# A change to a kernel

A Trainium2 kernel in raw Bass. Each change is traced through the code before it is run; then its result is given, and at the end why.

## The inputs

From the reference program:

~~~python
D_MODEL = 1024
BATCH = 1
SEQ = 512
DEPTH = 2
DEC_BATCH = 8
DEC_SEQ = 4
PAST_LEN = 256
PAGE_SIZE = 128
N_EVEN = (DEPTH + 1) // 2
N_ODD = DEPTH // 2
RET_HEADS = 4
RET_DK = 128
RET_DV = 128
RET_CHUNK = 128
RET_THETA = 10000.0
SG_GROUPS = 4
SG_CH = 128
SG_CHUNK = 128
RET_W = RET_HEADS * RET_DK
SG_W = SG_GROUPS * SG_CH
EVEN_IN = 4 * RET_W + 2 * SG_W
EVEN_OUT = RET_HEADS * RET_DV + SG_W
NSA_HEADS = 16
NSA_KV = 4
HEAD_DIM = D_MODEL // NSA_HEADS
NSA_REP = NSA_HEADS // NSA_KV
NSA_Q_W = NSA_HEADS * HEAD_DIM
NSA_KV_W = 6 * NSA_KV * HEAD_DIM
ODD_IN = NSA_Q_W + NSA_KV_W + 3 * NSA_HEADS
CMP_LEN = 32
CMP_STRIDE = 16
SEL_BLK = 64
SEL_TOPK = 16
SEL_QBLK = 64
WINDOW = 512
WIN_BLK = 128
ROPE_DIM = HEAD_DIM // 4
ROPE_THETA = 500000.0
ATTN_SCALE = HEAD_DIM ** -0.5
D_FF = ((8 * D_MODEL // 3 + 127) // 128) * 128
CONV_W = 3
EPS = 1e-6
NEG = -1e30
FORCE = 1e9
kernel_name = 'retnet_gmlp_nsa_convffn_hybrid_step'
~~~

The reference program's inputs, by name, type and shape:

~~~text
x_prompt: float32 [1, 512, 1024]
x_sample: float32 [8, 4, 1024]
state_ret: float32 [1, 8, 4, 128, 128]
cache_cmp: float32 [1, 20, 128, 2, 4, 64]
cache_sel: float32 [1, 20, 128, 2, 4, 64]
state_win: float32 [1, 8, 256, 2, 4, 64]
state_ffn: float32 [2, 8, 2, 5632]
page_table: int32 [8, 2]
norm_mix_pre: float32 [2, 1024]
norm_mix_post: float32 [2, 1024]
norm_ffn_pre: float32 [2, 1024]
norm_ffn_post: float32 [2, 1024]
e_w_in: float32 [1, 1024, 3072]
e_w_out: float32 [1, 1024, 1024]
e_sg_ln_g: float32 [1, 512]
e_sg_ln_b: float32 [1, 512]
e_sg_w: float32 [1, 4, 128, 128]
e_sg_b: float32 [1, 4, 128]
o_w_in: float32 [1, 1024, 2608]
o_w_out: float32 [1, 1024, 1024]
o_pe_k: float32 [1, 32, 64]
o_pe_v: float32 [1, 32, 64]
o_phi_k: float32 [1, 32, 64, 64]
o_phi_v: float32 [1, 32, 64, 64]
f_w_in: float32 [2, 1024, 5632]
f_conv_w: float32 [2, 3, 5632]
f_conv_b: float32 [2, 5632]
f_w_out: float32 [2, 2816, 1024]
~~~

## The kernel

This version passes the check below. Parts that the changes do not touch are left out, as marked.

~~~python
from contextlib import ExitStack
import numpy as np
import concourse.bass as bass
from concourse import mybir
F32 = mybir.dt.float32
F32R = mybir.dt.float32r
ALU = mybir.AluOpType
ACT = mybir.ActivationFunctionType
AX_X = mybir.AxisListType.X
P = 128
D = 1024
DC = D // P
SEQ, DB, DS = 512, 8, 4
NS = DB * DS
T = NS + SEQ
TH = T // 2
TQ = T // 4
NT = 1 + SEQ // P
RH, DK = 4, 128
FF = 2816
FH = FF // P // 2
G, R, HD = 4, 4, 64
PAST, PAGE = 256, 128
# ... lines 24 to 27 left out
NCS = (PAST + DS - 32) // 16 + 1
# ... lines 29 to 34 left out
UNIT = 2048
# ... lines 36 to 101 left out
        for half in range(2):
# ... lines 103 to 111 left out
UNITS = unit_plan()
FIRST_CHUNK = [sum(u[3] for u in UNITS[:n]) for n in range(len(UNITS) + 1)]
E_IN, E_OUT, F0 = 0, 12, 16
FFN_UNITS = 2 * (FH + DC)
O_IN = F0 + FFN_UNITS
O_OUT = O_IN + 11
F1 = O_OUT + 4
class Order:
    def __init__(self, eng, chain):
        self.eng, self.chain, self.count, self.last = eng, chain, {}, None
    def __call__(self, ins, sem=None):
        sem = self.chain if sem is None else sem
        self.count[id(sem)] = self.count.get(id(sem), 0) + 1
        ins.then_inc(sem, 1)
        self.last = (sem, self.count[id(sem)])
    def wait(self):
        self.eng.wait_ge(*self.last)
def build_program(nc, a, o):
    with ExitStack() as ctx:
# ... lines 131 to 135 left out
        place = {"at": 16512}
# ... lines 137 to 146 left out
        hH, hL = sb("hH", [P, DC, T], F32R), sb("hL", [P, DC, T], F32R)
        raw = sb("raw", [P, 2, UNIT])
        wH, wL = sb("wH", [P, 2, UNIT], F32R), sb("wL", [P, 2, UNIT], F32R)
        ident = sb("ident_sb", [P, P])
        spread = sb("spread_sb", [P, 4, P])
        mean_d, mean_k = sb("mean_d", [P, 32]), sb("mean_k", [P, 32])
# ... lines 153 to 160 left out
        aH, aL = sb("aH", [P, FH, T], F32R), sb("aL", [P, FH, T], F32R)
# ... lines 162 to 167 left out
        rows_in = sb("rows_in", [P, FH * P], at=top - FH * P * 4)
        rows_t = sb("rows_t", [P, FH, P], at=top - 2 * FH * P * 4)
        vct = sb("vct", [P, DB, 2, NCS], at=top - 2 * FH * P * 4 - DB * 2 * NCS * 4)
        rows_out = sb("rows_out", [64, FH * P])
        tail = sb("tail", [P, 2, 64])
# ... lines 173 to 179 stand in the diff
        silu_g, uT = sb("silu_g", [P, RH, T]), sb("uT", [P, RH, T])
        kN, qd, st = sb("kN", [P, RH, P]), sb("qd", [P, RH, P]), sb("st", [P, RH, P])
        decay, inner = sb("decay_sb", [P, RH, P]), sb("inner", [P, RH, P])
        sgb, wmT, sgw = sb("sgb", [P, 4, P]), sb("wmT", [P, 4, P]), sb("sgw", [P, 4, P])
# ... lines 184 to 189 left out
        decs, same_s, row_of_s = sb("decs", [NS, RH, NS]), sb("same_sb", [NS, NS]), sb("row_sb", [4, NS])
        lnt_at = place["at"]
        lnt, lng, lnb = sb("lnt", [P, 512]), sb("lng", [P, 512]), sb("lnb", [P, 512])
        tril = sb("tril", [P, P])
# ... lines 194 to 200 stand in the diff
        qds, inner_s = sb("qds", [P, RH, NS]), sb("inner_s", [NS, RH, NS])
        hsqs = [swp, cosE]
        place["at"] = R0
        xin = sb("xin", [P, NT, D])
        gin = sb("gin", [8, D])
        place["at"] = R0 + (DC + 2) * T * 4
# ... lines 207 to 212 left out
        qN, kvN, gN = sb("qN", [P, NT, D]), sb("kvN", [P, NT, 3 * 512]), sb("gN", [P, NT, 48])
# ... lines 214 to 220 left out
        qTj, ksT, kwT = sb("qTj", [P, R, SEQ]), sb("ksT", [P, 2, SEQ]), sb("kwT", [P, 2, SEQ])
        sm, pr, pT = sb("sm", [P, 2, SEQ]), sb("pr", [P, 2, SEQ]), sb("pT", [P, 2, SEQ])
# ... lines 223 to 240 left out
        gemm = [ctx.enter_context(nc.psum_tensor(f"gemm{n}", [P, 2, 512], F32)) for n in range(2)]
        misc = ctx.enter_context(nc.psum_tensor("misc", [P, 4, 512], F32))
        b4, b5, b6, b7 = (misc[:, n, :] for n in range(4))
# ... lines 244 to 248 left out
        raw_ready = [sem("raw_ready0"), sem("raw_ready1")]
        hi_ready, lo_ready = sem("hi_ready"), sem("lo_ready")
        gemm_done = sem("gemm_done")
        evacuated = [sem("evacuated0"), sem("evacuated1")]
        phase = sem("phase")
        h_hi, h_ready, ht_ready = sem("h_hi"), sem("h_ready"), sem("ht_ready")
        sq_ready, sq_used = sem("sq_ready"), sem("sq_used")
# ... lines 256 to 264 left out
        cmp_done, cmp_ev, vct_turned = sem("cmp_done"), sem("cmp_ev"), sem("vct_turned")
# ... lines 266 to 278 left out
        rows_land, rows_turned, rows_ev = sem("rows_land"), sem("rows_turned"), sem("rows_ev")
        prev_set, tap0, conv_done, gelu_done = sem("prev_set"), sem("tap0"), sem("conv_done"), sem("gelu_done")
        gated_ready, act_hi, act_ready = sem("gated_ready"), sem("act_hi"), sem("act_ready")
        tail_set, tail_turned, tail_ev, rows_stored = sem("tail_set"), sem("tail_turned"), sem("tail_ev"), sem("rows_stored")
# ... lines 283 to 286 left out
        qk_turned, qk_ev = sem("qk_turned"), sem("qk_ev")
        s_done, masked, exped, scaled, p_turned = sem("s_done"), sem("masked"), sem("exped"), sem("scaled"), sem("p_turned")
        p_ev, v_done = [sem("p_ev0"), sem("p_ev1")], sem("v_done")
        c_scored, c_sub, c_exped, c_ready, c_turned, c_ev = (sem("c_scored"), sem("c_sub"), sem("c_exped"), sem("c_ready"),
# ... lines 291 to 313 left out
        def sample_heads(z):
            j, g2, r2 = z // 4, (z // 2) % 2, z % 2
            c0 = 2 * (2 * j + g2)
            src = gemm[1][64 * g2:64 * g2 + 64, :, :].rearrange("p a (b j g r n) -> p (a b) j g r n", b=4, j=2, g=2, n=DS)
            def dst(h):
                return h[64 * r2:64 * r2 + 64, c0:c0 + 2, 0:NS].rearrange("p c (b n) -> p c b n", b=DB)
            return dst, src[:, :, j, g2, r2:r2 + 3:2, :].rearrange("p b c n -> p c b n")
# ... lines 321 to 326 stand in the diff
            if kind in ("even_in", "even_out", "odd_out"):
                w = {"even_in": a["e_w_in"], "even_out": a["e_w_out"], "odd_out": a["o_w_out"]}[kind][0]
                yield raw[:, s, :].rearrange("p (k n) -> p k n", k=DC), w[:, 256 * n:256 * n + 256].rearrange("(k p) n -> p k n", p=P)
            elif kind == "odd_in":
# ... lines 331 to 346 stand in the diff
                return t[:, u % 2, 0:FH * P]
            if kind == "odd_in" and n == 10:
                return t[:, u % 2, :].rearrange("p (k n) -> p k n", k=DC)[:, :, 0:48]
            return t[:, u % 2, :]
        landed, total = [], [0, 0]
        for u in range(len(UNITS)):
            total[u % 2] += 16 * (2 if UNITS[u][0] == "ffn_in" else 1)
            landed.append(total[u % 2])
        @block.sync
        def _(sp):
            sp.dma_start(ident[:, :], a["ident"]).then_inc(x_in, 16)
# ... lines 358 to 374 stand in the diff
            def turn(out, in_, sem_=None, k=P, base=0):
                ins = pe.transpose(out, in_, ident[base:base + k, base:base + k])
                if sem_ is not None:
                    order(ins, sem_)
                return ins
            def take_slot(c):
                if c >= 2:
                    pe.wait_ge(evacuated[c % 2], c // 2)
            def feature_chunk(u, j, nk, xh, xl, fill=None, ks=None, m=P, act_from=None, part_of=(0, None)):
                c = FIRST_CHUNK[u] + j
                width = P if nk == FH else 256
                if part_of[0] == 0:
                    take_slot(c)
                for n_k, k in list(enumerate(ks or range(nk)))[part_of[0]:part_of[1]]:
                    if fill is not None:
                        pe.wait_ge(h_ready, DC * fill + n_k + 1)
                    if act_from is not None:
                        pe.wait_ge(act_ready, act_from + k + 1)
                    at = k * width + (j * P if width == 256 else 0)
                    wh, wl = wH[:, u % 2, at:at + m], wL[:, u % 2, at:at + m]
                    for part, (w, x) in enumerate(((wh, xh), (wh, xl), (wl, xh))):
                        for n in range(2):
                            ins = pe.matmul(gemm[c % 2][0:m, n, 0:TH], w, x[:, k, n * TH:(n + 1) * TH],
                                            start=(n_k == 0 and part == 0), stop=(n_k == nk - 1 and part == 2))
                if part_of[1] is None:
                    order(ins, gemm_done)
            def token_chunk(u, t, width=256, fill=None):
# ... lines 402 to 404 left out
                for k in range(DC):
                    if fill is not None:
                        pe.wait_ge(h_ready, DC * fill + k + 1)
                    wh, wl = wH[:, u % 2, k * 256:k * 256 + width], wL[:, u % 2, k * 256:k * 256 + width]
                    xh, xl = hH[:, k, ts:ts + P], hL[:, k, ts:ts + P]
# ... lines 410 to 413 left out
            def unit(u):
                pe.wait_ge(lo_ready, u + 1)
            def square_sum(n, m, sq):
                pe.wait_ge(sq_ready, DC * n + m + 1)
                if m == 0 and n:
                    pe.wait_ge(root_ready, n)
                for q in range(4):
                    ins = pe.matmul(b4[32 * q:32 * q + 32, 0:TQ], mean_d[:, :], sq[m % 2][:, q * TQ:(q + 1) * TQ],
                                    start=(m == 0), stop=(m == DC - 1))
                order(ins, sq_used)
# ... lines 424 to 543 left out
            pe.wait_ge(evacuated[last % 2], last // 2 + 1)
# ... lines 545 to 585 left out
            def project_out(first, fill, n):
                for i in range(4):
                    unit(first + i)
                    for j in range(2):
                        if fill and 2 * i + j:
                            turn_pages(4 * i + 2 * j - 2)
                        feature_chunk(first + i, j, DC, hH, hL, fill if i == j == 0 else None, MIX_FIRST,
                                      part_of=(4 if fill and i == j == 0 else 0, None))
                        if 2 * i + j:
                            square_sum(n, 2 * i + j - 1, sqm)
                if fill:
                    turn_pages(DB * NPG - 2)
                square_sum(n, DC - 1, sqm)
# ... lines 599 to 651 stand in the diff
            compress(0, 4, 8)
            for m in range(DC):
                square_sum(2, m, sqm)
                compress(0, 8 + 3 * m, 11 + 3 * m)
# ... lines 656 to 661 left out
            def turn_rows():
                pe.wait_ge(o_ropes, 1)
                last = FIRST_CHUNK[O_IN + 2] - 1
                for c in (last - 1, last):
                    pe.wait_ge(evacuated[c % 2], c // 2 + 1)
# ... lines 667 to 678 left out
            for n in range(11):
                u = O_IN + n
                unit(u)
                if n == 10:
                    feature_chunk(u, 0, DC, hH, hL, m=48)
                    c = FIRST_CHUNK[u]
                    pe.wait_ge(evacuated[c % 2], c // 2 + 1)
# ... lines 686 to 702 left out
            def scores(n):
                j, qt, g2, r, br = attention_unit(n)
                half = slice(64 * g2, 64 * g2 + 64)
                keys = (qt + 1) * P
                if n >= 2:
                    pe.wait_ge(masked, n - 1)
                if n % 8 == 0:
                    if n:
                        pe.wait_ge(c_sub, n // 8)
                    for rr_ in range(R):
                        ins = pe.matmul(b6[:, rr_ * NCP:(rr_ + 1) * NCP], qTj[half, rr_, qt * P:(qt + 1) * P], kcP[half, j, :], start=True, stop=True)
                    order(ins, c_scored)
                order(pe.matmul(gemm[0][:, n % 2, 0:keys], qTj[half, r, qt * P:(qt + 1) * P], (ksT, kwT)[br][half, j, 0:keys],
                                start=True, stop=True), s_done)
            def turn_probs(n):
                _, qt, _, _, _ = attention_unit(n)
                pe.wait_ge(scaled, n + 1)
                if n >= 2:
                    pe.wait_ge(p_ev[n % 2], n // 2)
                for kt in range(qt + 1):
                    turn(gemm[1][:, n % 2, kt * P:(kt + 1) * P], pr[:, n % 2, kt * P:(kt + 1) * P], p_turned if kt == qt else None)
                if n % 8 == 0:
                    grp = n // 8
                    pe.wait_ge(c_ready, grp + 1)
                    if grp:
                        pe.wait_ge(c_ev, grp)
                    for r in range(R):
                        turn(b7[0:NCP, r * P:(r + 1) * P], cs[:, r, :], c_turned if r == R - 1 else None)
            def mix_values(n):
                j, qt, g2, r, br = attention_unit(n)
                g, grp = 2 * j + g2, n // 8
                pe.wait_ge(p_ev[n % 2], n // 2 + 1)
                if n % 8 == 0 and grp >= 2:
                    pe.wait_ge(o_lo, grp - 1)
                if n % 8 == 1:
                    pe.wait_ge(c_ev, grp + 1)
                out = misc[64 * (r % 2):64 * (r % 2) + 64, grp % 2, (r // 2) * P:(r // 2 + 1) * P]
                for kt in range(qt + 1):
                    ins = pe.matmul(out, kvN[:, 1 + kt, (2 * br + 3) * 256 + g * HD:(2 * br + 3) * 256 + (g + 1) * HD],
                                    pT[:, n % 2, kt * P:(kt + 1) * P], start=(br == 0 and kt == 0), stop=False)
# ... lines 743 to 769 stand in the diff
                for br in range(2):
                    n = 2 * b + br
                    if b:
                        pe.wait_ge(ks_ev, n - 1)
# ... lines 774 to 803 left out
            for b in range(DB):
# ... lines 805 to 819 left out
                for j in range(2):
                    at = (b % 4) * P + 64 * j
# ... lines 822 to 851 left out
        def _(act):
            order = Order(act, act_c)
            def activate(out, in_, func, sem_=None, **kw):
                order(act.activation(out, in_, func, **kw), sem_)
            def split_hi(u):
                if u >= LAST_UNIT:
                    return
                act.wait_ge(raw_ready[u % 2], landed[u])
                if u >= 2:
                    act.wait_ge(gemm_done, FIRST_CHUNK[u - 1])
                activate(unit_view(wH, u), unit_view(raw, u), ACT.Copy, hi_ready)
            def square(n, m, src, sq):
                if DC * n + m >= 2:
                    act.wait_ge(sq_used, DC * n + m - 1)
                activate(sq[m % 2], src, ACT.Square, sq_ready)
            def root(n):
                act.wait_ge(sq_used, DC * (n + 1))
# ... lines 869 to 871 left out
            def fill_hi(fill, k, src, first=0):
                if k == first and fill:
                    act.wait_ge(gemm_done, FIRST_CHUNK[FILL_AFTER[fill]])
# ... lines 875 to 879 left out
            def chunk_ready(c):
                act.wait_ge(gemm_done, c + 1)
# ... lines 882 to 936 left out
            def take_blocks(z):
                ps = gemm[1][:, 0, :] if z else b7
                act.wait_ge(cmp_done, z + 1)
                activate(pe_bias[:, z:z + 1], ps[:, 2 * DB * NCS:2 * DB * NCS + 1], ACT.Copy, bias_ev)
                act.wait_ge(bias_ev, z + 1)
                activate((kcs, vct)[z][:, :, :, :].rearrange("p b j m -> p j b m"),
                         ps[:, 0:2 * DB * NCS].rearrange("p (j b m) -> p j b m", j=2, b=DB), ACT.Identity, cmp_ev,
                         bias=pe_bias[:, z:z + 1])
            def project_out(first, n):
                for i in range(4):
                    split_hi(first + i + 1)
                    for j in range(2):
# ... lines 949 to 952 left out
                        act.wait_ge(evacuated[c % 2], c // 2 + 1)
# ... lines 954 to 957 left out
            def next_squares(n, post, sq):
                for m in range(DC):
                    act.wait_ge(x_ready, DC * post + m + 1)
                    square(n, m, xT[:, m, :], sq)
# ... lines 962 to 973 stand in the diff
                        U = up[e % 2]
                        for j in range(2):
                            c = FIRST_CHUNK[u] + j
                            ps = chunk_ready(c)
                            if j == 0 and e >= 2:
                                act.wait_ge(conv_done, 2 * e - 2)
                                act.wait_ge(tail_set, e - 1)
# ... lines 981 to 987 left out
                            w = rows_t[:, i, 32 * (2 * j + half):32 * (2 * j + half) + 32]
                            act.wait_ge(evacuated[c % 2], c // 2 + 1)
                            activate(conv[:, j, :], U[:, j, 0:CW], ACT.Identity, tap0, bias=w[:, 19:20], scale=w[:, 16:17])
                            if j == 0:
                                split_hi(u + 1)
# ... lines 993 to 1000 stand in the diff
                        if i == 0:
                            act.wait_ge(gemm_done, FIRST_CHUNK[first + half * (FH + DC)])
                        activate(aH[:, i, :], gated[:, :], ACT.Copy, act_hi)
                    for m in range(DC):
                        u = first + half * (FH + DC) + FH + m
# ... lines 1006 to 1009 left out
                        else:
                            act.wait_ge(evacuated[c % 2], c // 2 + 1)
# ... lines 1012 to 1015 left out
            def tail_out(e, i, half, layer):
                act.wait_ge(tail_turned, e + 1)
                if i == 0 and (half or layer):
                    act.wait_ge(rows_stored, 64 * (2 * layer + half))
                activate(rows_out[:, i * P:(i + 1) * P], b7[0:64, 0:P], ACT.Copy, tail_ev)
# ... lines 1021 to 1058 left out
            def exps(n):
                _, qt, _, _, _ = attention_unit(n)
                keys = (qt + 1) * P
                act.wait_ge(masked, n + 1)
                if n >= 2:
                    act.wait_ge(p_turned, n - 1)
                activate(pr[:, n % 2, 0:keys], sm[:, n % 2, 0:keys], ACT.Exp, exped, bias=negmax[:, n % 2:n % 2 + 1], scale=-1.0,
                         accum_out=rsum[:, n % 2:n % 2 + 1])
                if n % 8 == 0:
                    act.wait_ge(c_sub, n // 8 + 1)
                    activate(cs[:, :, :], cs[:, :, :], ACT.Exp, c_exped, scale=SCALE)
# ... lines 1070 to 1080 stand in the diff
                    if grp:
                        act.wait_ge(v_done, 8 * grp)
                    activate(cpT[:, :, :], b7[0:NCP, :].rearrange("p (r q) -> p r q", r=R), ACT.Copy, c_ev)
            def heads_hi(grp):
                j, qt, g2, _, _ = attention_unit(8 * grp)
# ... lines 1086 to 1107 stand in the diff
                    n = 2 * b + br
                    act.wait_ge(ks_turned, n + 1)
                    if b >= 2:
                        act.wait_ge(ss_done, n - 3)
                    activate(kTs[:, b % 2, br, :, 0:PAST], misc[:, br, :].rearrange("p (j t) -> p j t", j=2), ACT.Copy, ks_ev)
# ... lines 1113 to 1139 left out
            for z in range(8):
                dst, src = sample_heads(z)
# ... lines 1142 to 1156 left out
        def _(dve):
# ... lines 1158 to 1169 left out
            def fill_lo(fill, k, src, first=0):
                dve.wait_ge(h_hi, DC * fill + (k - first) % DC + 1)
# ... lines 1172 to 1232 left out
            def rope(c, what, j):
                rc = 2 * what + j
                dst, h = (qT, rc) if what < 2 else (kT, rc - 4)
                scale = 1.0 if what < 2 else DK ** -0.5
# ... lines 1237 to 1275 left out
            def sample_states(h):
                dve.wait_ge(s0_done, h + 1)
                for bb, bank in enumerate((b4, b5)):
                    part = s0[:, 4 * bb:4 * bb + 4, h % 2, :]
# ... lines 1280 to 1292 left out
            for n in range(12):
# ... lines 1294 to 1296 left out
                for j in range(UNITS[u][3]):
# ... lines 1298 to 1300 left out
                    elif what >= 10:
                        dve.wait_ge(gemm_done, c + 1)
                        order(dve.tensor_copy(svn[:, j, 256 * (what % 2):256 * (what % 2) + 256], gemm[c % 2][:, 0, 0:256]), evacuated[c % 2])
                    elif what in (8, 9):
                        m = 2 * (what - 8) + j
                        dve.wait_ge(gemm_done, c + 1)
# ... lines 1307 to 1324 left out
            dve.wait_ge(evacuated[last % 2], last // 2 + 1)
# ... lines 1326 to 1347 left out
            def ffn(layer):
                first = F0 if layer == 0 else F1
                for half in range(2):
# ... lines 1351 to 1371 left out
                    for m in range(DC):
                        u = first + half * (FH + DC) + FH + m
                        split_lo(u + 1)
                        if half:
                            c = FIRST_CHUNK[u]
                            dve.wait_ge(gemm_done, c + 1)
# ... lines 1378 to 1386 left out
            for n in range(11):
# ... lines 1388 to 1390 left out
                if what in (4, 6, 8, 0, 1, 2, 3):
                    last = FIRST_CHUNK[u + 1] - 1
                    dve.wait_ge(evacuated[last % 2], last // 2 + 1)
# ... lines 1394 to 1418 left out
            def mask(n):
                _, qt, _, _, _ = attention_unit(n)
                keys = (qt + 1) * P
                dve.wait_ge(s_done, n + 1)
                if n >= 2:
                    dve.wait_ge(exped, n - 1)
                order(dve.tensor_tensor_reduce(sm[:, n % 2, 0:keys], gemm[0][:, n % 2, 0:keys], causal[:, SEQ - keys:SEQ], -SCALE, BIG,
                                               ALU.add, ALU.min, negmax[:, n % 2:n % 2 + 1]), masked)
                if n % 8 == 0:
                    grp = n // 8
                    dve.wait_ge(c_scored, grp + 1)
                    if grp:
                        dve.wait_ge(c_turned, grp)
                    order(dve.tensor_tensor(cs[:, :, :], b6[:, 0:R * NCP].rearrange("p (r m) -> p r m", r=R),
                                            cmask[:, qt, :].unsqueeze(1).to_broadcast([P, R, NCP]), ALU.add))
                    order.wait()
                    order(dve.tensor_reduce(cmx[:, :], cs[:, :, :], AX_X, ALU.max))
                    order.wait()
                    order(dve.tensor_tensor(cs[:, :, :], cs[:, :, :], cmx[:, :].unsqueeze(2).to_broadcast([P, R, NCP]), ALU.subtract), c_sub)
            def scale(n):
                j, qt, g2, r, br = attention_unit(n)
                g = 2 * j + g2
                keys = (qt + 1) * P
                dve.wait_ge(exped, n + 1)
                order(dve.reciprocal(rscale[:, n % 2:n % 2 + 1], rsum[:, n % 2:n % 2 + 1]))
                order.wait()
                gate = gN[:, qt + 1, (br + 1) * 16 + g * R + r:(br + 1) * 16 + g * R + r + 1]
                order(dve.tensor_scalar(pr[:, n % 2, 0:keys], pr[:, n % 2, 0:keys], rscale[:, n % 2:n % 2 + 1], gate, ALU.mult, ALU.mult), scaled)
                if n % 8 == 0:
                    dve.wait_ge(c_exped, n // 8 + 1)
                    order(dve.tensor_reduce(crs[:, 0, :], cs[:, :, :], AX_X, ALU.add))
                    order.wait()
                    order(dve.tensor_tensor(cs[:, :, :], cs[:, :, :], cvalid[:, qt, :].unsqueeze(1).to_broadcast([P, R, NCP]), ALU.mult))
                    order(dve.reciprocal(crs[:, 1, :], crs[:, 0, :]))
                    order.wait()
# ... lines 1454 to 1467 stand in the diff
                c0 = 2 * (2 * j + g2)
                cols = slice(NS + qt * P, NS + (qt + 1) * P)
# ... lines 1470 to 1487 stand in the diff
            order(dve.tensor_reduce(csm[:, :], cpsum, AX_X, ALU.max))
            order.wait()
            order(dve.tensor_tensor(css[:, :, :], cpsum, csm[:, :].unsqueeze(2).to_broadcast([P, DB, NCS]), ALU.subtract), z_sub)
# ... lines 1491 to 1518 left out
            for z in range(8):
                dve.wait_ge(o_hi, 16 + 8)
                dst, src = sample_heads(z)
# ... lines 1522 to 1529 left out
        def _(pool):
# ... lines 1531 to 1534 left out
            for dst, src in ((spread[:, :, :], a["spread"].rearrange("p (q m) -> p q m", q=4)),
                             (gin[0:2, :], a["norm_mix_pre"]), (gin[2:4, :], a["norm_mix_post"]),
                             (gin[4:6, :], a["norm_ffn_pre"]), (gin[6:8, :], a["norm_ffn_post"])):
                pool.dma_start(dst, src).then_inc(loads, 16)
            order(pool.memset(pool_mark[:, :], 0.0), phase)
            for dst, src in ((decay[:, :, :], by4(a["decay"])), (decs[:, :, :], by4(a["decay_s"])),
# ... lines 1541 to 1546 left out
                pool.dma_start(dst, src).then_inc(e_in, 16)
# ... lines 1548 to 1577 left out
            def load_ffn_rows(layer):
                for q in range(4):
                    cols = slice(q * FH * P, (q + 1) * FH * P)
                    pool.dma_start(rows_in[32 * q:32 * q + 16, :], a["state_ffn"][layer].rearrange("b r f -> (b r) f")[:, cols]).then_inc(rows_land, 16)
                    pool.dma_start(rows_in[32 * q + 16:32 * q + 19, :], a["f_conv_w"][layer][:, cols]).then_inc(rows_land, 16)
                    pool.dma_start(rows_in[32 * q + 19:32 * q + 20, :], a["f_conv_b"][layer:layer + 1, cols]).then_inc(rows_land, 16)
            def ffn(layer):
                order(pool.memset(rows_in[:, :], 0.0))
                if layer == 0:
                    order.wait()
                    load_ffn_rows(layer)
                    pool.wait_ge(cmp_ev, 2)
# ... lines 1590 to 1595 left out
                pool.wait_ge(rows_ev, 3 * (layer + 1))
                first = F0 if layer == 0 else F1
                for half in range(2):
                    for i in range(FH):
# ... lines 1600 to 1607 left out
                        if e >= 2:
                            pool.wait_ge(tail_turned, e - 1)
                        for j in range(2):
                            c = FIRST_CHUNK[first + half * (FH + DC) + i] + j
                            pool.wait_ge(evacuated[c % 2], c // 2 + 1)
# ... lines 1613 to 1615 left out
                    pool.wait_ge(tail_ev, e + 1)
# ... lines 1617 to 1623 left out
            for dst, src in ((cosO[:, :, :], a["cos_odd"].rearrange("p (t d) -> p t d", t=NT)),
                             (sinO[:, :, :], a["sin_odd"].rearrange("p (t d) -> p t d", t=NT))):
                pool.dma_start(dst, src).then_inc(o_in, 16)
# ... lines 1627 to 1635 left out
            for dst, src in ((causal[:, :], a["causal"]), (cmask[:, :, :], by4(a["cmp_mask"])), (cvalid[:, :, :], by4(a["cmp_valid"]))):
                pool.dma_start(dst, src).then_inc(b_in, 16)
            pool.wait_ge(o_ropes, 7)
            for br, name in enumerate(("cmp_rows", "sel_rows", "win")):
                dst = o[f"{name}_prompt"][0, 0].rearrange("(t p) z g d -> p t (z g d)", p=P)
                pool.dma_start(dst, kvN[:, 1:NT, 512 * br:512 * br + 512]).then_inc(rows_out_done, 16)
                if br < 2:
                    dst = o[f"{name}_sample"][0].rearrange("b s z g d -> (b s) (z g d)")
                    pool.dma_start(dst, kvN[0:NS, 0, 512 * br:512 * br + 512]).then_inc(rows_out_done, 16)
                else:
                    for b in range(DB):
                        pool.dma_start(win_out[b, PAST:KS, :], kvN[DS * b:DS * (b + 1), 0, 512 * br:512 * br + 512]).then_inc(rows_out_done, 16)
# ... lines 1648 to 1655 left out
            for g in range(G):
                for r in range(R):
                    at = 32 * g + DS * r
                    pool.dma_start(gS[at:at + DS, :, :], scratch.rearrange("(b n) h e -> n h b e", b=DB)[:, g * R + r, :, :]).then_inc(gs_in, 16)
# ... lines 1660 to 1700 left out
LAST_UNIT = len(UNITS)
# ... lines 1702 to 1726 left out
~~~

## The check

Each version is built for the chip and then run in the instruction-level simulator with its race detector on. The run must end, and the outputs must be finite and agree with the reference within bounds. A version can fail by a data race, a semaphore race, a deadlock, NaN or inf, wrong values, a read of memory that it has not written, or a refusal by the build. The simulator fills memory that was never written with NaN and refuses most reads of bytes that still belong to an earlier tile. The race detector takes semaphore waits and drains, with what follows from them, as order. Queue order serves between TensorE's matmuls and transposes, except in the row-tile case below; on another engine it does not order a compute instruction's write after an earlier compute instruction's read, whatever the distance. It also counts as data races, when nothing orders them, two engines on one PSUM bank and 32-partition quadrant, reads included; two matmuls from different row tiles of one tiling mode into one bank and quadrant; and two Pool instructions in which different Q7 cores both read or both write the same 16 partitions, the cores being counted from each operand's start partition. A wait on an engine's compute instruction covers its earlier compute instructions. Most reads of SBUF or PSUM bytes last written under another tensor's name are refused, padding included.

## Change 1, to the kernel above

~~~diff
--- before.py
+++ after.py
@@ -173,7 +173,6 @@
         sqf = [conv[:, 0, 0:T], conv[:, 1, 0:T]]
         sqm_t = sb("sqm", [P, 2, T], at=R0 + DC * T * 4)
         sqm = [sqm_t[:, 0, :], sqm_t[:, 1, :]]
-        end_ffn = place["at"]
         place["at"] = R0
         qT, kT = sb("qT", [P, RH, T]), sb("kT", [P, RH, T])
         vN, svn = sb("vN", [P, NT, 512]), sb("svn", [P, NT, 512])
@@ -194,7 +193,6 @@
         lns = sb("lns", [P, 4, NT * 4])
         vB = sb("vB", [NS, DB, P])
         s0 = sb("s0", [P, DB, 2, P])
-        end_even = place["at"]
         place["at"] = lnt_at
         kNs = sb("kNs", [NS, RH, P])
         place["at"] = sin_at
@@ -321,6 +319,7 @@
         def attention_unit(n):
             grp, w = n // 8, n % 8
             return grp // 8, (grp % 8) // 2, grp % 2, w // 2, w % 2
+        FIRST_TURNS = [(0, z) for z in range(R + 2)] + [(1, R), (1, R + 1)]
         def unit_source(u):
             kind, layer, n, _ = UNITS[u]
             s = u % 2
@@ -331,16 +330,6 @@
                 width = 48 if n == 10 else 256
                 yield (raw[:, s, :].rearrange("p (k n) -> p k n", k=DC)[:, :, 0:width],
                        a["o_w_in"][0][:, 256 * n:256 * n + width].rearrange("(k p) n -> p k n", p=P))
-            elif kind == "ffn_in":
-                half, i = n
-                for ab in range(2):
-                    col = ab * FF + (half * FH + i) * P
-                    yield (raw[:, s, :].rearrange("p (k n) -> p k n", k=DC)[:, :, P * ab:P * ab + P],
-                           a["f_w_in"][layer][:, col:col + P].rearrange("(k p) n -> p k n", p=P))
-            else:
-                half, m = n
-                yield (raw[:, s, 0:FH * P].rearrange("p (k n) -> p k n", k=FH),
-                       a["f_w_out"][layer][half * FH * P:(half + 1) * FH * P, P * m:P * m + P].rearrange("(k p) n -> p k n", p=P))
         def unit_view(t, u):
             kind, _, n, _ = UNITS[u]
             if kind == "ffn_out":
@@ -358,17 +347,45 @@
             sp.dma_start(xin[0:NS, 0, :], a["x_sample"].rearrange("b s d -> (b s) d")).then_inc(x_in, 16)
             for n in range(2):
                 sp.dma_start(xin[:, 1 + 2 * n:3 + 2 * n, :], a["x_prompt"][0][256 * n:256 * n + 256, :].rearrange("(t p) d -> p t d", p=P)).then_inc(x_in, 16)
-            for u in range(LAST_UNIT):
+            def load_unit(u):
+                if u >= 2:
+                    sp.wait_ge(lo_ready, u - 1)
+                for dst, src in unit_source(u):
+                    sp.dma_start(dst, src).then_inc(raw_ready[u % 2], 16)
+            def load_ffn(layer):
+                for half in range(2):
+                    u0 = (F0 if layer == 0 else F1) + half * (FH + DC)
+                    w_in = a["f_w_in"][layer].rearrange("(k p) (c n) -> p k c n", p=P, n=P)
+                    w_out = a["f_w_out"][layer][half * FH * P:(half + 1) * FH * P, :].rearrange("(k p) (m n) -> p k m n", p=P, n=P)
+                    def load_in(slot, i):
+                        for ab in range(2):
+                            sp.dma_start(raw[:, slot, :].rearrange("p (k n) -> p k n", k=DC)[:, :, P * ab:P * ab + P],
+                                         w_in[:, :, i + (ab * 2 * FH + half * FH), :]).then_inc(raw_ready[slot], 16)
+                    with sp.Fori(0, FH // 2) as t:
+                        for z in range(2):
+                            sp.wait_ge(lo_ready, t * 2 + (u0 + z - 1))
+                            load_in((u0 + z) % 2, t * 2 + z)
+                    u1 = u0 + FH
+                    sp.wait_ge(lo_ready, u1 - 2)
+                    load_in((u1 - 1) % 2, FH - 1)
+                    with sp.Fori(0, DC // 2) as t:
+                        for z in range(2):
+                            slot = (u1 + z) % 2
+                            sp.wait_ge(lo_ready, t * 2 + (u1 + z - 1))
+                            sp.dma_start(raw[:, slot, 0:FH * P].rearrange("p (k n) -> p k n", k=FH),
+                                         w_out[:, :, t * 2 + z, :]).then_inc(raw_ready[slot], 16)
+            for u in range(F0):
                 if u == E_OUT + 3:
                     sp.wait_ge(phi_clear, 2)
                     for z, phi in enumerate((phiK, phiV)):
                         name = ("o_phi_k", "o_phi_v")[z]
                         for g in range(2):
                             sp.dma_start(phi[64 * g:64 * g + 64, :, 64 * g:64 * g + 64], a[name][0].rearrange("l d e -> d l e")).then_inc(phi_in, 16)
-                if u >= 2:
-                    sp.wait_ge(lo_ready, u - 1)
-                for dst, src in unit_source(u):
-                    sp.dma_start(dst, src).then_inc(raw_ready[u % 2], 16)
+                load_unit(u)
+            load_ffn(0)
+            for u in range(O_IN, F1):
+                load_unit(u)
+            load_ffn(1)
         @block.tensor
         def _(pe):
             order = Order(pe, pe_c)
@@ -599,53 +616,80 @@
                 if fill:
                     compress(0, 0, 4)
                 spread_rstd(n)
-            def rows_in_turned(layer, i0=0, i1=FH):
+            def rows_in_turned(layer):
                 pe.wait_ge(rows_land, ROWS_LAND * (layer + 1))
-                for i in range(i0, i1):
-                    n = i // 4 + 3 * layer
-                    if i % 4 == 0 and n:
-                        pe.wait_ge(rows_ev, n)
-                    turn(b7[:, (i % 4) * P:(i % 4 + 1) * P], rows_in[:, i * P:(i + 1) * P],
+                for i in range(FH):
+                    turn(misc[:, 3 - i // 4, (i % 4) * P:(i % 4 + 1) * P], rows_in[:, i * P:(i + 1) * P],
                          rows_turned if i % 4 == 3 or i == FH - 1 else None)
             def tail_turn(e):
                 pe.wait_ge(tail_set, e + 1)
                 if e:
                     pe.wait_ge(tail_ev, e)
                 turn(b7[0:64, 0:P], tail[:, e % 2, :], tail_turned)
+            def ffn_product(weight_slot, chunk, j, nk, xh, xl):
+                width, (count, odd) = P if nk == FH else 256, chunk
+                pe.wait_ge(evacuated[odd], count)
+                for k in range(nk):
+                    at = k * width + (j * P if width == 256 else 0)
+                    wh, wl = wH[:, weight_slot, at:at + P], wL[:, weight_slot, at:at + P]
+                    for part, (w, x) in enumerate(((wh, xh), (wh, xl), (wl, xh))):
+                        for n in range(2):
+                            ins = pe.matmul(gemm[odd][:, n, 0:TH], w, x[:, k, n * TH:(n + 1) * TH],
+                                            start=(k == 0 and part == 0), stop=(k == nk - 1 and part == 2))
+                ins.then_inc(gemm_done, 1)
             def ffn(layer, fill, n):
                 if layer == 0:
-                    pe.wait_ge(cmp_ev, 1)
-                    rows_in_turned(layer, 0, 4)
                     last = FIRST_CHUNK[F0] - 1
                     pe.wait_ge(evacuated[1], last // 2 + 1)
                     compress(1, 0, CL)
-                    rows_in_turned(layer, 4)
-                else:
-                    rows_in_turned(layer)
                 first = F0 if layer == 0 else F1
                 for half in range(2):
-                    for i in range(FH):
-                        u, e = first + half * (FH + DC) + i, (2 * layer + half) * FH + i
-                        unit(u)
-                        feature_chunk(u, 0, DC, hH, hL, fill if i == half == 0 else None)
-                        if i == 0 and half == 0:
-                            pe.wait_ge(rows_ev, 3 * (layer + 1))
-                            if layer == 0:
-                                pe.wait_ge(cmp_ev, 2)
-                                for b in range(DB):
-                                    turn(misc[0:2 * NCS, 1 + b // 4, (b % 4) * P:(b % 4 + 1) * P],
-                                         vct[:, b, :, :].rearrange("p j m -> p (j m)"), vct_turned if b == DB - 1 else None)
-                        if i:
-                            tail_turn(e - 1)
-                        feature_chunk(u, 1, DC, hH, hL)
-                    for m in range(DC):
-                        u = first + half * (FH + DC) + FH + m
-                        unit(u)
-                        feature_chunk(u, 0, FH, aH, aL, act_from=None if m else (2 * layer + half) * FH)
+                    u0, e0 = first + half * (FH + DC), (2 * layer + half) * FH
+                    c0 = FIRST_CHUNK[u0]
+                    unit(u0)
+                    feature_chunk(u0, 0, DC, hH, hL, fill if half == 0 else None)
+                    if half == 0:
+                        if layer == 0:
+                            pe.wait_ge(cmp_ev, 1)
+                        rows_in_turned(layer)
+                        pe.wait_ge(rows_ev, 3 * (layer + 1))
+                        if layer == 0:
+                            pe.wait_ge(cmp_ev, 2)
+                            for b in range(DB):
+                                turn(misc[0:2 * NCS, 1 + b // 4, (b % 4) * P:(b % 4 + 1) * P],
+                                     vct[:, b, :, :].rearrange("p j m -> p (j m)"), vct_turned if b == DB - 1 else None)
+                    feature_chunk(u0, 1, DC, hH, hL)
+                    with pe.Fori(0, FH // 2) as t:
+                        for z in range(2):
+                            i = 1 + z
+                            pe.wait_ge(lo_ready, t * 2 + (u0 + i + 1))
+                            for j in range(2):
+                                odd = (c0 + j) % 2
+                                if j:
+                                    pe.wait_ge(tail_set, t * 2 + (e0 + i))
+                                    pe.wait_ge(tail_ev, t * 2 + (e0 + i - 1))
+                                ffn_product((u0 + i) % 2, (t * 2 + ((c0 + 2 * i + j) // 2), odd), j, DC, hH, hL)
+                            turn(b7[0:64, 0:P], tail[:, (e0 + i - 1) % 2, :]).then_inc(tail_turned, 1)
+                    e = e0 + FH - 1
+                    u1, c1 = u0 + FH, c0 + 2 * FH
+                    for m in range(2):
+                        unit(u1 + m)
+                        feature_chunk(u1 + m, 0, FH, aH, aL, act_from=None if m else e0)
                         if m == 0:
                             tail_turn(e)
-                        if half and m:
-                            square_sum(n, m - 1, sqf)
+                        elif half:
+                            square_sum(n, 0, sqf)
+                    with pe.Fori(0, DC // 2 - 1) as t:
+                        for z in range(2):
+                            m = 2 + z
+                            pe.wait_ge(lo_ready, t * 2 + (u1 + m + 1))
+                            ffn_product((u1 + m) % 2, (t + (c1 + m) // 2, (c1 + m) % 2), 0, FH, aH, aL)
+                            if half:
+                                pe.wait_ge(sq_ready, t * 2 + (DC * n + m))
+                                for q in range(4):
+                                    ins = pe.matmul(b4[32 * q:32 * q + 32, 0:TQ], mean_d[:, :],
+                                                    sqf[(m - 1) % 2][:, q * TQ:(q + 1) * TQ], start=False, stop=False)
+                                ins.then_inc(sq_used, 1)
                 square_sum(n, DC - 1, sqf)
                 spread_rstd(n)
             project_out(E_OUT, 1, 1)
@@ -743,27 +787,31 @@
                 if br:
                     ins = pe.matmul(out, vcP[:, j, g2 * HD:(g2 + 1) * HD], cpT[:, r, :], start=False, stop=True)
                 order(ins, v_done)
-            for j in range(2):
-                if j:
+            def turn_in(n, j, z):
+                if n >= 2:
+                    pe.wait_ge(qk_ev, n - 1)
+                for t in range(4):
+                    if z < R:
+                        src = qN[:, t + 1, (j * R + z) * P:(j * R + z + 1) * P]
+                    else:
+                        src = kvN[:, t + 1, (2 * (z - 3)) * 256 + j * P:(2 * (z - 3)) * 256 + (j + 1) * P]
+                    turn(misc[:, 2 + n % 2, t * P:(t + 1) * P], src, qk_turned if t == 3 else None)
+            for n, (j, z) in enumerate(FIRST_TURNS):
+                turn_in(n, j, z)
+            for n in range(128 + 3):
+                if n == 64:
+                    pe.wait_ge(c_sub, 8)
                     pe.wait_ge(c_ev, 8)
-                for z in range(6):
-                    n = 6 * j + z
-                    if n >= 2:
-                        pe.wait_ge(qk_ev, n - 1)
-                    for t in range(4):
-                        if z < R:
-                            src = qN[:, t + 1, (j * R + z) * P:(j * R + z + 1) * P]
-                        else:
-                            src = kvN[:, t + 1, (2 * (z - 3)) * 256 + j * P:(2 * (z - 3)) * 256 + (j + 1) * P]
-                        turn(misc[:, 2 + n % 2, t * P:(t + 1) * P], src, qk_turned if t == 3 else None)
-                pe.wait_ge(qk_ev, 6 * (j + 1))
-                for n in range(64 * j, 64 * j + 67):
-                    if n < 64 * j + 64:
-                        scores(n)
-                    if 64 * j + 2 <= n < 64 * j + 66:
-                        turn_probs(n - 2)
-                    if n >= 64 * j + 3:
-                        mix_values(n - 3)
+                    for z in range(R):
+                        turn_in(8 + z, 1, z)
+                if n < 128:
+                    if n % 64 == 0:
+                        pe.wait_ge(qk_ev, 8 + 4 * (n // 64))
+                    scores(n)
+                if 2 <= n < 130:
+                    turn_probs(n - 2)
+                if n >= 3:
+                    mix_values(n - 3)
             meet(pe, order, 4)
             def rows_turn(b):
                 pe.wait_ge(row_in[b % 4], 48 * (b // 4 + 1))
@@ -962,12 +1010,12 @@
                 root(n)
             def ffn(layer, n):
                 first = F0 if layer == 0 else F1
+                if layer == 0:
+                    take_blocks(1)
                 for b in range(3):
                     act.wait_ge(rows_turned, 3 * layer + b + 1)
                     w = min(4, FH - 4 * b)
-                    activate(rows_t[:, 4 * b:4 * b + w, :], b7[:, 0:w * P].rearrange("p (i r) -> p i r", i=w), ACT.Copy, rows_ev)
-                    if layer == b == 0:
-                        take_blocks(1)
+                    activate(rows_t[:, 4 * b:4 * b + w, :], misc[:, 3 - b, 0:w * P].rearrange("p (i r) -> p i r", i=w), ACT.Copy, rows_ev)
                 for half in range(2):
                     for i in range(FH):
                         u, e = first + half * (FH + DC) + i, (2 * layer + half) * FH + i
@@ -993,8 +1041,8 @@
                                 if e == 0:
                                     act.wait_ge(vct_turned, 1)
                                     activate(vcs[:, :, :], misc[0:2 * NCS, 1:3, :].rearrange("p a (b e) -> p (a b) e", b=4), ACT.Copy)
-                                if i:
-                                    tail_out(e - 1, i - 1, half, layer)
+                            elif i:
+                                tail_out(e - 1, i - 1, half, layer)
                         act.wait_ge(conv_done, 2 * e + 1)
                         activate(conv[:, 0, :], conv[:, 0, :], ACT.Gelu_apprx_tanh, gelu_done)
                         act.wait_ge(gated_ready, e + 1)
@@ -1070,11 +1118,10 @@
             def take_probs(n):
                 _, qt, _, _, _ = attention_unit(n)
                 keys = (qt + 1) * P
-                if n % 2 == 0:
-                    act.wait_ge(p_turned, n + 1)
-                    if n >= 2:
-                        act.wait_ge(v_done, n - 1)
-                    activate(pT[:, 0, 0:keys], gemm[1][:, 0, 0:keys], ACT.Copy, p_ev[0])
+                act.wait_ge(p_turned, n + 1)
+                if n >= 2:
+                    act.wait_ge(v_done, n - 1)
+                activate(pT[:, n % 2, 0:keys], gemm[1][:, n % 2, 0:keys], ACT.Copy, p_ev[n % 2])
                 if n % 8 == 0:
                     grp = n // 8
                     act.wait_ge(c_turned, grp + 1)
@@ -1086,22 +1133,23 @@
                 act.wait_ge(v_done, 8 * (grp + 1))
                 c0 = 2 * (2 * j + g2)
                 activate(hH[:, c0:c0 + 2, NS + qt * P:NS + (qt + 1) * P], misc[:, grp % 2, 0:2 * P].rearrange("p (c q) -> p c q", c=2), ACT.Copy, o_hi)
-            for j in range(2):
-                for z in range(6):
-                    n = 6 * j + z
-                    act.wait_ge(qk_turned, n + 1)
-                    if j and z == 0:
-                        act.wait_ge(s_done, 64)
-                    activate(qTj[:, z, :] if z < R else (ksT, kwT)[z - R][:, j, :], misc[:, 2 + n % 2, :], ACT.Copy, qk_ev)
-                for n in range(64 * j, 64 * j + 67):
-                    if n >= 64 * j + 3:
-                        take_probs(n - 3)
-                    if n < 64 * j + 64:
-                        exps(n)
-                    if n >= 64 * j + 3:
-                        if (n - 3) % 8 == 1 and n - 3 > 64 * j + 8:
-                            heads_hi((n - 3) // 8 - 1)
-                heads_hi(8 * j + 7)
+            def take_in(n, j, z):
+                act.wait_ge(qk_turned, n + 1)
+                activate(qTj[:, z, :] if z < R else (ksT, kwT)[z - R][:, j, :], misc[:, 2 + n % 2, :], ACT.Copy, qk_ev)
+            for n, (j, z) in enumerate(FIRST_TURNS):
+                take_in(n, j, z)
+            for n in range(128 + 3):
+                if n >= 3:
+                    take_probs(n - 3)
+                if n == 64:
+                    act.wait_ge(s_done, 64)
+                    for z in range(R):
+                        take_in(8 + z, 1, z)
+                if n < 128:
+                    exps(n)
+                if (n - 3) % 8 == 1 and n - 3 > 8:
+                    heads_hi((n - 3) // 8 - 1)
+            heads_hi(15)
             meet(act, order, 4)
             def take_keys(b):
                 for br in range(2):
@@ -1454,14 +1502,6 @@
                     order(dve.tensor_tensor(crs[:, 0, :], crs[:, 1, :], gN[:, qt + 1, g * R:(g + 1) * R], ALU.mult))
                     order.wait()
                     order(dve.tensor_tensor(cs[:, :, :], cs[:, :, :], crs[:, 0, :].unsqueeze(2).to_broadcast([P, R, NCP]), ALU.mult), c_ready)
-            def take_probs(n):
-                _, qt, _, _, _ = attention_unit(n)
-                keys = (qt + 1) * P
-                if n % 2:
-                    dve.wait_ge(p_turned, n + 1)
-                    if n >= 2:
-                        dve.wait_ge(v_done, n - 1)
-                    order(dve.tensor_copy(pT[:, 1, 0:keys], gemm[1][:, 1, 0:keys]), p_ev[1])
             def heads_lo(grp):
                 j, qt, g2, _, _ = attention_unit(8 * grp)
                 dve.wait_ge(o_hi, grp + 1)
@@ -1470,18 +1510,14 @@
                 order(dve.tensor_tensor(hL[:, c0:c0 + 2, cols], misc[:, grp % 2, 0:2 * P].rearrange("p (c q) -> p c q", c=2),
                                         hH[:, c0:c0 + 2, cols].bitcast(F32), ALU.subtract), o_lo)
             dve.wait_ge(b_in, BIN_LOADS)
-            for j in range(2):
-                for n in range(64 * j, 64 * j + 67):
-                    if n >= 64 * j + 3:
-                        take_probs(n - 3)
-                    if n < 64 * j + 64:
-                        mask(n)
-                    if 64 * j + 1 <= n < 64 * j + 65:
-                        scale(n - 1)
-                    if n >= 64 * j + 3:
-                        if (n - 3) % 8 == 1 and n - 3 > 64 * j + 8:
-                            heads_lo((n - 3) // 8 - 1)
-                heads_lo(8 * j + 7)
+            for n in range(128 + 3):
+                if n < 128:
+                    mask(n)
+                if 1 <= n < 129:
+                    scale(n - 1)
+                if (n - 3) % 8 == 1 and n - 3 > 8:
+                    heads_lo((n - 3) // 8 - 1)
+            heads_lo(15)
             meet(dve, order, 4)
             dve.wait_ge(z_scored, 1)
             cpsum = gemm[0][:, 0, 0:DB * NCS].rearrange("p (b m) -> p b m", b=DB)
~~~

### Trace

1. Hunks in order.
- Names `end_ffn` and `end_even` go.
- `FIRST_TURNS` is added.
- `unit_source` loses its FFN branches; `sync` gains `load_unit` and `load_ffn` with `sp.Fori` (`raw`, `raw_ready`, `lo_ready`).
- PE: `rows_in_turned` spreads over `misc` banks 3, 2, 1; `ffn_product` and `pe.Fori` loops appear; the tail turn moves after chunk 1.
- PE attention: one loop of 131 trips, `turn_in` on banks 2 and 3.
- ACT: `take_blocks(1)` moves first; rows come from `misc[:, 3 - b]`; `tail_out` moves to `j == 1`; `take_probs` covers all n; `take_in` added.
- DVE: `take_probs` removed, loop flattened.

2. Names. No printed line reads `end_ffn` or `end_even`. Lines left out cannot be checked.

3. Do the rolled loads fetch the same blocks in the same slots? F0=16, FFN_UNITS=38, O_IN=54, F1=69, and the plan ends at 107. `range(F0)` includes 15, so the phi loads stay. Column block `i + (ab*2*FH + half*FH)` is 22·ab+11·half+i, which is the old `col` over P. Trips t=0..4 give i=0..9. The wait `t*2 + (u0+z-1)` is u-1: t=0 gives 15 for u=16, t=4, z=1 gives 24 for u=25. Then i=10 waits `u1 - 2`=25 for u=26. The output loop gives m=0..7 with wait u-1 and slot parity u%2, since t adds 2. `raw_ready` still gets 32 per input unit and 16 per output unit, as `landed` counts. Each slot is reloaded only after `lo_ready` u-1, so increments to one semaphore stay apart.

4. PE input loop. The chunk is c0+2i+j with i=1+z+2t, so c//2 = t*2+(c0+2(1+z)+j)//2, as written, and parity is (c0+j)%2. Trips give i=1..10, with i=0 unrolled. `lo_ready` t*2+u0+i+1 is u+1. For the tail of e-1, old `tail_turn(e-1)` waited `tail_set` e and `tail_ev` e-1; the new expressions give exactly these. First trip, e=1: 1 and 0; last, e=10: 10 and 9. Slot `(e0+i-1)%2` holds under +2t.

5. Does the later tail turn hang? PE in trip e waits, before chunk 1, for `tail_set` e. The printed pool waits for that are both chunks of e-1 evacuated and `tail_turned` e-2, all from earlier trips. `tail_ev` e-1 is ACT's `tail_out(e-2)`, issued in ACT trip e-1 after its chunk 1, and it needs only PE's turn in trip e-1. ACT `tail_out(e-1)` now follows chunk 1 of e, and PE's turn follows that matmul without waiting on ACT's next step. `split_hi(u+1)` is already issued at j=0. No cycle forms in the printed lines. Bank b7 is rewritten only after `tail_ev`, so ACT and PE do not meet there.

6. Output loop. m=0 and 1 are unrolled: `act_from` e0 at m=0, then the last tail turn, and `square_sum(n, 0)` at m=1. Trips t=0..2 give m=2..7. Count t+(c1+m)//2 is c//2. `sq_ready` t*2+DC*n+m equals DC*n+(m-1)+1. `sqf[(m-1)%2]` keeps parity; m-1 runs 1..6, so start and stop are both False, and the last sum is the unrolled `square_sum(n, DC-1)`. `Order` counts are not advanced by `then_inc`, but the count feeds only `order.wait`, and no printed PE wait of that kind follows one of these semaphores.

7. Rows on three banks. Who last touched banks 1, 2, 3? Rows now follow `feature_chunk(u0, 0, ..., fill)`, which waits `h_ready` up to DC*fill+8, so the normalised input is complete. The code of `spread_rstd` is left out, so its banks are not visible. At layer 0, b7 is still read by `take_blocks(0)`; `pe.wait_ge(cmp_ev, 1)` closes that. i//4 = 0, 1, 2 maps to banks 3, 2, 1, and `rows_turned` fires at i=3, 7, 10; ACT reads `misc[:, 3 - b]` after count b+1, a bank PE has finished. The vct turns into banks 1 and 2 follow `rows_ev` 3(layer+1).

8. Does the new order deadlock? ACT goes `take_blocks(1)`, then rows, then chunk 0. PE goes compress(1), chunk 0, rows, `cmp_ev` 2. compress(1) no longer sits behind any rows. Chunk 0 needs fills; ACT's `ffn` shows none before its own wait on chunk 0, so they must be issued before it. gemm[1] bank 0, read by `take_blocks(1)`, is rewritten only by chunk 1 after `cmp_ev` 2: `evacuated[1]` there pairs with an odd `last`, so c0 is even and chunk 0 uses gemm[0]. The vcs read at e=0 comes after `vct_turned`, which PE issues before chunk 1, while ACT still sits in j=0.

9. Attention turns. `FIRST_TURNS` has 8 entries: j=0 z=0..5, then (1,4), (1,5). `turn_in` n waits `qk_ev` n-1, freeing its bank 2+n%2. Scores(0) waits `qk_ev` 8. ksT and kwT have a separate slice for j, so both halves can live together; only qTj is reused.

10. Trip 64. PE waits `c_sub` 8 (DVE has read b6 of group 7) and `c_ev` 8 (ACT has read b7), then turns n=8..11 into b6, b7, b6, b7. ACT: `take_probs(61)` needs `p_turned` 62 (PE trip 63) and `v_done` 60 (PE trip 62), both earlier. Then `act.wait_ge(s_done, 64)` closes the qTj overwrite against scores 0..63. PE scores(64) waits `qk_ev` 12 = 8+4 and so rewrites b6 after the reads. b7 is next written at turn_probs(64), later. ACT's exps(64) stands after its four copies. No circle.

11. ACT now copies every probability tile. `p_ev[n%2]` counts remain n//2+1 and n//2. pT slot n%2 is overwritten after `v_done` n-1, that is mix n-2. ACT reads gemm[1] bank n%2 while PE may write the other bank; the same bank waits for `p_ev`. At trip n, ACT needs turn n-3 from PE trip n-1; PE mix(n-3) needs that copy, and ACT trip n-1 ends on `masked` n from scores(n-1). All point backward.

12. Did the removed DVE waits order something else? The rscale slot is rewritten at n after `exped` n+1; exps(n) itself waited `p_turned` n-1, which followed `scaled` n-1, so the old read is covered. sm and negmax rewrite after `exped` n-1. rsum is overwritten by exps(n), behind the same `p_turned`. cs and cmx are held by `c_turned` and `order.wait()`. The order survives without p_turned on DVE.

13. Heads. n-3 = 9, 17, ..., 121 gives groups 0..14, including 65 for group 7; group 15 follows the loop. Mix of group 9 (n=72, PE trip 75) waits `o_lo` 8, from DVE trip 68, after ACT's `o_hi` 8 and `v_done` 64 in PE trip 66. Group 8 waits `o_lo` 7, trip 60. Both `o_hi` and `o_lo` keep ascending order.

14. Weighing. Counts, parities, banks and hand-offs agree at first, middle and last trips. The riskiest new access is the qTj overwrite and reuse of b6/b7 at trip 64; `act.wait_ge(s_done, 64)` with `c_sub` 8, `c_ev` 8 and `qk_ev` 12 closes it. What remains is the rows' use of banks 1 and 2 against unseen readers, and register waits in the loops. The forecast is a pass.

Verdict before the run: it passes the check (chance of passing: 83 in 100).

### Result

The version passed the check.

## Why change 1 passed

A near version failed with a data race:

~~~text
PsumBankConflict: PSUM bank conflict (core 0): PE WRITE(misc) and the earlier Activation READ(misc) both use PSUM bank 7, partitions 0-31, and nothing orders them: the earlier instruction is Activation instruction #178 and engine PE is only synchronized with Activation instructions through #176.
Prior Instruction I-9888 : ACT Activation wait:S[tail_turned]>=2 out=[dt.float32@rows_out_77_set+128:[[1408, 64], [1, 128]]] in=[dt.float32@misc_set+1536:[[2048, 64], [1, 128]], 0, 1, 0] func=ActivationFunctionType.Copy  update:S[tail_ev]++1
[cut]
~~~

From that version to this one:

~~~diff
--- before.py
+++ after.py
@@ -668,6 +668,5 @@
                                 if j:
                                     pe.wait_ge(tail_set, t * 2 + (e0 + i))
-                                    if e0 + i > 1:
-                                        pe.wait_ge(tail_ev, t * 2 + (e0 + i - 1))
+                                    pe.wait_ge(tail_ev, t * 2 + (e0 + i - 1))
                                 ffn_product((u0 + i) % 2, (t * 2 + ((c0 + 2 * i + j) // 2), odd), j, DC, hH, hL)
                             turn(b7[0:64, 0:P], tail[:, (e0 + i - 1) % 2, :]).then_inc(tail_turned, 1)
~~~

The easy place to break is the rolled tail turn. Each `z` body turns a tail into `b7`, and ACT must have copied the previous one out with `tail_out` before that. The loop body is emitted once per `z`, so a Python `if` is decided once, whereas `t` changes per trip.

The near version guarded the wait with `if e0 + i > 1:`. At layer 0, half 0, `z` = 0, `e0 + i` is 1. The wait was therefore left out of that body for all five trips, not only the first. At `t` = 1 the block is e = 3. It rewrites `b7` without needing `tail_ev` 2.

The message fits. The Activation read waits for `tail_turned` 2 and writes `rows_out` at +128, which is i = 1, so it is the second copy. It reads `misc` at +1536, which is `b7`, PSUM bank 7. PE was ordered only through #176, and the read is #178. The PE write is likely the turn at `t` = 1, `z` = 0; its id is not in the printed part.

The passing version always emits `pe.wait_ge(tail_ev, t * 2 + (e0 + i - 1))`. It asks 0 on the first trip, which holds at once, and 2 at `t` = 1. The deciding rule, that two engines on one bank and quadrant need an order, is in the message; the Trainium skill's PSUM page states the same hazard.

On a chip. No chip run of this version is shown, and a pass in the simulator leaves that open.

The trace in hindsight. The forecast was right. Step 4 decided it: it worked out the waits as "1 and 0" on the first trip and 10 and 9 on the last. Step 5 added that `b7` is rewritten only after `tail_ev`, which is exactly what the near version lost. Step 14 ranked trip 64 as riskiest, while the near run broke at the tail turn.

No step's conclusion is false. One clause of step 5 is too narrow: `tail_out` "needs only PE's turn" leaves out its printed wait on `rows_stored`, made when its `i` is 0 in any half after the first.

Step 2 (the removed names), step 7 (`spread_rstd` and the earlier readers of the misc banks) and step 8 (fills issued before ACT's `ffn`) rested on left-out lines. The pass settles those three for the simulator, along with the register waits doubted in step 14.

To carry over. When an unrolled loop is rolled into `Fori`, check each Python condition around a wait against every trip its body serves: one that skips a first-trip wait skips it on later trips too, whereas a wait whose value works out to 0 is harmless.
